# A change to a kernel

A Trainium2 kernel in raw Bass. Each change is traced through the code before it is run; then its result is given, and at the end why.

## The inputs

From the reference program:

~~~python
D_MODEL = 1024
BATCH = 1
SEQ = 512
DEPTH = 2
GRID_W = 64
CTX_LEN = 256
D_FF = 4 * D_MODEL
N_MOD = 6
MLA_HEADS = 8
QK_NOPE = 64
QK_ROPE = 32
QK_DIM = QK_NOPE + QK_ROPE
V_DIM = 64
MLA_WIDTH = MLA_HEADS * V_DIM
Q_LORA = 256
KV_LORA = 128
AXIS_DIM = QK_ROPE // 2
ROPE_THETA = 10000.0
Q_BLOCK = 128
SM_SCALE = 1.0 / math.sqrt(QK_DIM)
CONF_WIDTH = 256
CONF_K = 31
SC_WIDTH = 256
SC_K = 3
MIX_WIDTH = MLA_WIDTH + CONF_WIDTH + SC_WIDTH
Q_END = Q_LORA
KV_START = Q_END
KV_END = KV_START + KV_LORA
ROPE_END = KV_END + QK_ROPE
CONF_END = ROPE_END + 2 * CONF_WIDTH
IN_WIDTH = CONF_END + 3 * SC_WIDTH
EPS = 1e-6
DEPTH_2 = 1
HEAD_DIM = 64
ROPE_DIMS = HEAD_DIM // 4
ROPE_THETA_2 = 500000.0
NORM_EPS = 1e-6
NEG_INF = -1e30
NSA_HEADS = 8
NSA_KV_GROUPS = 2
NSA_Q_PER_KV = NSA_HEADS // NSA_KV_GROUPS
CMP_BLOCK = 32
CMP_STRIDE = 16
CMP_HIDDEN = 256
SLC_BLOCK = 64
SLC_TOPN = 16
FORCE_SCORE = 1e3
WIN = 512
NSA_QBLOCK = 64
DIL_PATTERNS = ((128, 1), (512, 4), (2048, 16))
def setup_inputs(seed=0):
    out = dict(first_inputs(seed))
    for name, value in second_inputs(seed + 1).items():
        if name != "x":
            out[name + "_2"] = value
    return out
def setup_inputs(seed=0):
    import zlib
    import numpy as np
    out = dict(_drawn_inputs(seed))
    spreads = {}
    factors = {'g_q': 4.124,
     'conf_dw_b': 3.534,
     'conf_ln_b': 4.733,
     'norm1_g_2': 4.546,
     'nsa_q_norm_2': 8.0,
     'nsa_k_norm_2': 8.0,
     'cmp_pe_k_2': 6.522,
     'dil_q_norm_2': 8.0,
     'dil_k_norm_2': 8.0,
     'cmp_pe_v_2': 6.922,
     'norm2_g_2': 8.0}
    for name, (base, spread) in spreads.items():
        noise = np.random.default_rng([zlib.crc32(name.encode()), seed]).standard_normal(out[name].shape)
        drawn = base * np.exp(spread * noise) if base else spread * noise
        out[name] = __import__('jax').numpy.asarray(drawn.astype(out[name].dtype))
    for name, factor in factors.items():
        out[name] = (out[name] * factor).astype(out[name].dtype)
    return out
~~~

## The kernel

This version passes the check below. Parts that the changes do not touch are left out, as marked.

~~~python
from contextlib import ExitStack
import numpy as np
import concourse.bass as bass
from concourse import mybir
ALU = mybir.AluOpType
ACT = mybir.ActivationFunctionType
AX = mybir.AxisListType
F32 = mybir.dt.float32
FR = mybir.dt.float32r
U32 = mybir.dt.uint32
EPS = 1e-6
NEG = -1e30
LAT = (0, 512)
MOMENTS = (0, 192, 512)
# ... lines 15 to 20 stand in the diff
C_N1, C_N2, C_QN, C_KN, C_DQ, C_DK = 0, 8, 16, 17, 20, 23
UW = 16 + 512 + 16 + 256 + 16
Z_KINDS = ["kv", "kr", "q0", "q1", "g0", "a0", "g1", "a1", "h0", "c0", "h1", "c1", "b0", "b1"]
Z2_KINDS = ["kvc0", "kvc1", "q0", "q1", "q2", "q3", "ks", "kw"]
NAT = [slice(128 * i, 128 * i + 128) for i in range(4)]
STRIDED = [slice(a, 512, 4) for a in range(4)]
PART_OF = {event: part for part, events in {
    "att_products": ("k_mm", "q_mm", "v_mm", "rot", "scores", "turned", "values", "pair", "turned_sums", "center"),
    "sparse_products": ("hid_mm", "hidt_mm", "kz_mm", "vcm_mm", "gate_mm", "bones", "rot2", "bs_mm", "bt_mm", "ns_mm", "nt_mm", "no_mm"),
# ... lines 30 to 36 stand in the diff
    "sparse_evicted": ("bs_exp", "ptc", "ns_exp", "ns_turned", "yn"),
    "dilated_evicted": ("mg", "ds_exp", "ds_turned", "yd"),
    "route_evicted": ("qp", "keys", "g_exp", "chosen", "g"),
    "mix_evicted": ("z_act", "m_hi", "y", "relu", "act_hi", "down0"),
    "peer_evicted": ("gelu", "w_hi", "pd0"),
# ... lines 42 to 48 stand in the diff
    "head_rows": ("rope_scaled", "rope_sin", "rope_cos", "rope_add", "blocks"),
    "sparse_rows": ("bs_masked", "bs_max", "bs_less", "bs_sum", "bs_recip", "bs_gate", "bs_gated", "bs_ready",
# ... lines 51 to 57 left out
class Signal:
    def __init__(self, sem, step):
        self.sem, self.step, self.value, self.at = sem, step, 0, {}
# ... lines 61 to 63 left out
class Engine:
    def __init__(self, k, e):
        self.k, self.e, self.seen, self.recent, self.split_to = k, e, {}, None, -1
    def wait_ge(self, name, key):
        if self.k.counting:
            return
        part = PART_OF.get(name, name)
        s = self.k.signals[part]
        value = s.at[name, key]
        if self.seen.get(part, 0) < value:
            self.seen[part] = value
            self.e.wait_ge(s.sem, value)
    def done(self, name, key, step=1):
        part = PART_OF.get(name, name)
        s = self.k.signals.get(part)
        if s is None:
            s = self.k.signals[part] = Signal(self.k.nc.alloc_semaphore(f"s_{part}"), step)
        s.value += step
        assert self.k.counting or s.at[name, key] == s.value, (name, key)
        s.at[name, key] = s.value
        if step == 1:
            self.recent = (name, key)
        return s.sem, step
# ... lines 87 to 94 left out
class Ring:
    def __init__(self, bufs):
        self.bufs, self.at = bufs, {}
        self.begin()
    def begin(self):
        self.free, self.held = [(i, ()) for i in range(len(self.bufs))], {}
    def take(self, eng, key, *ends):
        i, before = self.free.pop(0)
        for end in before:
            eng.wait_ge(*end)
        self.at[key] = self.bufs[i]
        if ends:
            self.free.append((i, ends))
        else:
            self.held[key] = i
        return self.bufs[i]
    def give(self, key, *ends):
        self.free.append((self.held.pop(key), ends))
    def of(self, key):
        return self.at.get(key, self.bufs[0])
class Linear:
    def __init__(self, name, nslab, K, ncol, segs, hh, hl, ready, ends, side=1, order=None):
        self.name, self.nslab, self.K, self.ncol, self.hh, self.hl = name, nslab, K, ncol, hh, hl
        self.segs = segs if callable(segs) else lambda c: segs
        self.ready, self.ends, self.side, self.order = ready, ends, side, order or list(range(K))
# ... lines 120 to 132 left out
class Room:
    def __init__(self, nc, at):
        self.nc, self.at = nc, at
    def tensor(self, name, shape, dt=F32):
# ... lines 137 to 139 left out
        t = self.nc.alloc_sbuf_tensor_at(name, shape, dt, offset=self.at)
        self.at += (size + 31) // 32 * 32
        return t
def memory(k, nc, io):
# ... lines 144 to 151 stand in the diff
    k.WKV = nc.alloc_sbuf_tensor_at("WKV", [128, 1024], F32, offset=base.at)
    k.td = [new(f"TD{i}", [128, 768]) for i in range(2)]
    k.rs = [new(f"RS{i}", [128, 768]) for i in range(2)]
    k.epsc = new("epsc", [128, 1])
    k.ident = new("ident", [128, 128])
    k.ones = new("ones", [128, 128])
# ... lines 158 to 162 left out
    k.cols = [new(f"cols{i}", [128, 165]) for i in range(2)]
    k.MODs = [new(f"MODs{i}", [128, 48, 2]) for i in range(2)]
    k.mrow = [new(f"mrow{i}", [128, 256]) for i in range(2)]
    k.csil = new("csil", [128, 48])
    k.AB = new("AB", [128, 6, 8, 2])
# ... lines 168 to 176 left out
    k.U = new("U", [128, 2, UW])
    k.CH = new("CH", [128, 2, UW])
    k.g2 = [new(f"G2{i}", [128, 768]) for i in range(2)]
    k.AHm = nc.alloc_sbuf_tensor_at("AHm", [128, 4, 768], FR, offset=r.at)
    k.ALm = nc.alloc_sbuf_tensor_at("ALm", [128, 4, 768], FR, offset=r.at + 12288)
# ... lines 182 to 189 stand in the diff
    k.V = new("V", [128, 6, 512])
    k.qr = [new(f"QR{i}", [96, 768]) for i in range(2)]
# ... lines 192 to 280 left out
def plan_slabs(k, io):
    plan = []
    mods = [[("mod", l, s) for s in range(25)] for l in range(2)]
    k.mods = {}
    def put(name, i, src):
        plan.append((name, i, True, src))
    def mod(m):
        if m[2] < 24:
            plan.append((m[0:2], m[2], False, io["w_mod"][m[1], m[2]]))
    def woven(name, n, src, rest, each):
        for i in range(n):
            put(name, i, src(i))
            now = [rest.pop(0) for _ in range(min(each(i), len(rest)))]
# ... lines 294 to 301 stand in the diff
        woven(("w_o", l), 4, lambda s: io["w_o"][l, s], rest, lambda s: 1)
        rest = mods[1] if l == 0 else []
        for g in range(8):
            woven(("up", l, g), 2, lambda s: io["w1"][l, 2 * g + s], rest, lambda s: min(g, 1))
            woven(("down", l, g), 2, lambda s: io["w2"][l, 2 * g + s], rest, lambda s: min(g, 1))
    def plain(name, n, src):
# ... lines 308 to 331 left out
    k.slab_of = {(name, i): n for n, (name, i, _, _) in enumerate(plan)}
    k.split_at = [n for n, p in enumerate(plan) if p[2]]
    k.ordinal = {n: i for i, n in enumerate(k.split_at)}
    k.slab_end = {}
def both(l):
    return [LAT, CTX] if l == 0 else [LAT]
def which(s0):
    return 0 if s0 < 512 else 1
def landed_slab(n):
# ... lines 341 to 371 stand in the diff
    if n >= len(k.plan) or not k.plan[n][2] or n <= act.split_to or n in quarters_of(k):
        return
# ... lines 374 to 381 stand in the diff
        return
# ... lines 383 to 399 stand in the diff
        p = k.psum.take(pe, ("mod", l, s))
        w = place_of(k, n)[:, :].rearrange("p (k n) -> p k n", k=8)
        pe.wait_ge("csil", 0)
        pe.wait_ge(*landed_slab(n))
        for kk in range(8):
            q = 32 * (kk % 4)
            mm = pe.e.matmul(p[q:q + 32, 0:256], k.csil[:, 2 * kk:2 * kk + 32], w[:, kk, :], start=(kk < 4), stop=(kk >= 4),
                             tile_position=(0, q))
        mm.then_inc(*pe.done("mod_mm", (l, s)))
    for q in mod_closes(l, s):
        tensor_mod_close(k, pe, l, q)
def tensor_mod_close(k, pe, l, s):
# ... lines 412 to 418 stand in the diff
    if s == 24:
        return
# ... lines 421 to 432 stand in the diff
        vector_mod_close(k, dve, l, q)
def vector_mod_close(k, dve, l, s):
    p, o = k.psum.of(("mod", l, s)), B_MOD + 2 * s
    dve.wait_ge("mod_col", (l, s))
    m = k.MODs[l][:, 2 * s:2 * s + 2, :]
    dve.e.tensor_reduce(m, p[:, 512:768].rearrange("p (c g r) -> p c r g", c=2, g=4)[:, :, 0:2, :], AX.X,
                        ALU.add).then_inc(*dve.done("mod_sum", (l, s)))
    dve.wait_ge("mod_sum", (l, s))
    dve.e.tensor_tensor(
        m, m, k.cols[l][:, o:o + 2].rearrange("p (c v) -> p c v", v=1).broadcast_to([128, 2, 2]),
        ALU.add).then_inc(*dve.done("mod_set", (l, s)))
def vector_scales(k, dve, l, dst, m, g, plus):
    dve.wait_ge("mod_set", (l, 4 * m + 3))
    for v in range(2):
        dve.e.scalar_tensor_tensor(k.AB[:, dst, :, v], k.MODs[l][:, 8 * m:8 * m + 8, v], plus, k.cols[l][:, g:g + 8],
                                   ALU.add, ALU.mult).then_inc(*dve.done("scale", (l, dst, v)))
def vector_scale_squares(k, dve, l, d):
# ... lines 450 to 456 stand in the diff
        out = {}
# ... lines 458 to 471 stand in the diff
                cs = slice(128 * (c % L.per), 128 * (c % L.per) + 128)
                for kk in part:
                    first, last = kk == L.order[0], kk == L.order[-1]
                    if n in quarters_of(k):
                        q = 4 * kk // L.K
                        pe.wait_ge("slab_lo", (n, q) if q < 3 else n)
                    pe.wait_ge(*L.ready(kk))
                    for (s0, sn) in L.segs(c):
                        o, z = out[c][:, s0:s0 + sn], slice(s0, s0 + sn)
                        pe.e.matmul(o, wh[:, kk, cs], L.hh[:, kk, z], start=first, stop=False)
                        pe.e.matmul(o, wh[:, kk, cs], L.hl[:, kk, z], start=False, stop=False)
# ... lines 483 to 488 stand in the diff
            tensor_mod(k, pe, *mods.pop(0)[1:])
def scalar_linear(k, act, L):
    for begun, g in L.groups():
        mods = [m for s in begun for m in k.mods[L.name, s]] + (mods if not begun else [])
        for s in begun:
            scalar_split(k, act, k.slab_of[L.name, s])
# ... lines 495 to 502 left out
def vector_linear(k, dve, L):
    for begun, g in L.groups():
        mods = [m for s in begun for m in k.mods[L.name, s]] + (mods if not begun else [])
# ... lines 506 to 515 left out
def scalar_square(k, act, name, c, src, a, b, squares=None):
    t = (squares or k.TA).take(act, (name, c), ("stat", (name, c)))
    act.e.activation(t[:, a:b], src[:, a:b], ACT.Square).then_inc(*act.done("square", (name, c)))
def scalar_square_summed(k, act, name, c, src, a, b):
    t = k.TA.take(act, (name, c), ("sq_sum", (name, c + 1)) if c < 6 else ("stat", (name, c)))
    act.e.activation(t[:, a:b], src[:, a:b], ACT.Square).then_inc(*act.done("square", (name, c)))
def vector_square_sum(k, dve, name, c, a, b):
    t, before = k.TA.of((name, c)), k.TA.of((name, c - 1))
    dve.wait_ge("square", (name, c))
    if c > 1:
        dve.wait_ge("sq_sum", (name, c - 1))
    dve.e.tensor_tensor(t[:, a:b], t[:, a:b], before[:, a:b], ALU.add).then_inc(*dve.done("sq_sum", (name, c)))
def tensor_stat_sum(k, pe, name, segs, ring=None):
    ring = ring or k.psum
    p = ring.take(pe, ("stat", name), ("rstd_ln", name))
    for c in (6, 7):
        t = k.TA.of((name, c))
        pe.wait_ge(*(("sq_sum", (name, 6)) if c == 6 else ("square", (name, 7))))
        for (s0, sn) in segs:
            mm = pe.e.matmul(p[:, s0:s0 + sn], k.ones[:, :], t[:, s0:s0 + sn], start=(c == 6), stop=(c == 7))
        mm.then_inc(*pe.done("stat", (name, c)))
def tensor_stat(k, pe, name, c, n, segs, ring=None, squares=None, keep=False):
    ring, squares = ring or k.psum, squares or k.TA
    if c == 0:
        ring.take(pe, ("stat", name))
    p, t = ring.of(("stat", name)), squares.of((name, c))
    pe.wait_ge("square", (name, c))
    for (s0, sn) in segs:
        mm = pe.e.matmul(p[:, s0:s0 + sn], k.ones[:, :], t[:, s0:s0 + sn], start=(c == 0), stop=(c == n - 1))
    mm.then_inc(*pe.done("stat", (name, c)))
    if c == n - 1 and not keep:
        ring.give(("stat", name), ("rstd_ln", name))
def scalar_rstd(k, act, name, n, D, segs, ring, *ends):
    scalar_rstd_log(k, act, name, n, D, segs, ring, *ends)
    scalar_rstd_root(k, act, name, segs)
def scalar_rstd_log(k, act, name, n, D, segs, ring, *ends):
    a, b = span(segs)
    p = ring.of(("stat", name))
    r = k.RS.take(act, name, *ends)
    act.wait_ge("stat", (name, n - 1))
    act.e.activation(r[:, a:b], p[:, a:b], ACT.Ln, bias=k.epsc[:, 0:1], scale=1.0 / D).then_inc(*act.done("rstd_ln", name))
def scalar_rstd_root(k, act, name, segs):
    a, b = span(segs)
# ... lines 559 to 566 stand in the diff
            act.wait_ge("norm_t", (name, c, s0))
            for end in free:
                act.wait_ge(*end)
            if shift:
                act.e.activation(hh[:, c, z], t[:, z], ACT.Identity, bias=shift(c, s0)).then_inc(
# ... lines 572 to 578 stand in the diff
            z = slice(s0, s0 + sn)
            b = shift(c, s0) if shift else 0.0
            dve.wait_ge("norm_hi", (name, c, s0))
            for end in free:
                dve.wait_ge(*end)
            i = dve.e.scalar_tensor_tensor(hl[:, c, z], t[:, z], b, hh[:, c, z].bitcast(F32), ALU.add, ALU.subtract)
# ... lines 585 to 597 stand in the diff
    return "norm_t", (name, n - 1, segs[-1][0])
def scalar_y_squares(k, act, y, d, c, segs):
    a, b = span(segs)
    act.wait_ge("scale", (y[1], d, 1))
    over = ("sq_sum", (y, c + 1)) if c < 6 and d == 1 else ("moments", (y, c))
    t = k.TA.take(act, ("yy", y, c), over)
    act.e.activation(t[:, a:b], k.Y[:, c, a:b], ACT.Square).then_inc(*act.done("square", ("yy", y, c)))
    if c < 7 and d == 1:
        t = k.RS.take(act, ("gy", y, c), over)
        for (s0, sn) in segs:
            z, v = slice(s0, s0 + sn), which(s0)
            i = act.e.activation(t[:, z], k.Y[:, c, z], ACT.Square, scale=k.AB[:, d, c, v:v + 1])
        i.then_inc(*act.done("square", ("gy", y, c)))
def vector_xy(k, dve, y, d, c, segs):
    dve.wait_ge("scale", (y[1], d, 1))
    t = k.TD.take(dve, ("xy", y, c), ("sq_sum", (y, c + 1)) if c < 6 else ("moments", (y, c)))
    for (s0, sn) in segs:
# ... lines 615 to 619 left out
    i.then_inc(*dve.done("xy", (y, c)))
def vector_sums(k, dve, y, c, a, b, all_three):
    sums = (("xy", k.TD), ("yy", k.TA), ("gy", k.RS))
    dve.wait_ge("xy", (y, c))
    if all_three:
        dve.wait_ge("square", ("yy", y, c))
        dve.wait_ge("square", ("gy", y, c))
    if c > 1:
        dve.wait_ge("sq_sum", (y, c - 1))
    for kind, ring in sums if all_three else sums[0:1]:
        t, before = ring.of((kind, y, c)), ring.of((kind, y, c - 1))
        i = dve.e.tensor_tensor(t[:, a:b], t[:, a:b], before[:, a:b], ALU.add)
    i.then_inc(*dve.done("sq_sum", (y, c)))
def tensor_moments(k, pe, y, d, l, segs):
    p = k.psum.take(pe, ("moments", y), ("summed", y))
    pe.wait_ge("scale_sq", (l, d))
    for c in (6, 7):
        if c == 6:
            pe.wait_ge("sq_sum", (y, 6))
        for m, o in enumerate(MOMENTS):
            if c == 7:
                pe.wait_ge(*(("xy", (y, 7)) if m == 2 else ("square", ("yy", y, 7))))
            src = k.TD.of(("xy", y, c)) if m == 2 else k.RS.of(("gy", y, 6)) if m == 1 and c == 6 else k.TA.of(("yy", y, c))
            for (s0, sn) in segs:
                v, n, z = which(s0), sn // 4, o + s0 // 4
                w = k.AB[:, (4 + d // 2, d)[m - 1], 7, v:v + 1].broadcast_to([128, 32]) if c == 7 and m > 0 else k.ones[:, 0:32]
                for q in range(4):
                    mm = pe.e.matmul(p[32 * q:32 * q + 32, z:z + n], w, src[:, s0 + n * q:s0 + n * q + n],
                                     start=(c == 6 and m != 1 and s0 == 0), stop=(c == 7 and m > 0 and s0 == segs[-1][0]),
                                     tile_position=(0, 32 * q))
        mm.then_inc(*pe.done("moments", (y, c)))
def tensor_moment(k, pe, y, l, c, segs):
    p = k.psum.of(("moments", y))
    pe.wait_ge("scale_sq", (l, 3))
    pe.wait_ge("square", ("yy", y, c))
    for m, o in enumerate(MOMENTS if c > 5 else MOMENTS[0:2]):
        if m == 2:
            pe.wait_ge(*(("sq_sum", (y, 6)) if c == 6 else ("xy", (y, 7))))
        src = (k.TD.of(("xy", y, c)) if m == 2 else k.TA.of(("yy", y, c)))
        for (s0, sn) in segs:
# ... lines 660 to 667 left out
def tensor_rows(k, pe, names, i, segs):
    p, t = k.psum.take(pe, ("rows", names[i]), ("rstd", names[i])), k.TA.of(("roots", names[0]))
    pe.wait_ge(("inverse1", "inverse2")[i], names[0])
    n, o = sum(sn for _, sn in segs) // 4, 192 * (1 - i)
    for q in range(4):
        mm = pe.e.matmul(p[:, 256 * q:256 * q + n], k.ident[:, 32 * q:32 * q + 1].broadcast_to([128, 128]), t[:, o:o + n],
                         start=True, stop=True)
    mm.then_inc(*pe.done("rows_mm", names[i]))
def scalar_roots(k, act, names, segs, slab, ss):
# ... lines 677 to 684 left out
    act.e.activation(t[:, 576:576 + n], ss[:, 0:n], ACT.Sqrt, bias=k.epsc[:, 0:1],
                     scale=1.0 / 1024).then_inc(*act.done("root2", y))
    for name in names:
        r = k.RS.take(act, name, norm_end(name, 8, segs))
        act.wait_ge("rows_mm", name)
        rows = k.psum.of(("rows", name))[:, :].rearrange("p (q n) -> p q n", q=4)
        for (s0, sn) in segs:
            i = act.e.activation(r[:, s0:s0 + sn].rearrange("p (q n) -> p q n", q=4), rows[:, :, s0 // 4:(s0 + sn) // 4], ACT.Copy)
        i.then_inc(*act.done("rstd", name))
def vector_roots(k, dve, names, segs, xx, ss):
# ... lines 695 to 704 left out
    dve.e.scalar_tensor_tensor(u, p[:, MOMENTS[2]:MOMENTS[2] + n], 2.0, u, ALU.mult, ALU.add).then_inc(*dve.done("gains", (y, 1)))
# ... lines 706 to 708 left out
    dve.e.tensor_tensor(ss[:, 0:n], u, xx[:, 0:n], ALU.add).then_inc(*dve.done("summed", y))
    dve.wait_ge("root2", y)
    dve.e.reciprocal(t[:, 0:n], t[:, 576:576 + n]).then_inc(*dve.done("inverse2", y))
def vector_add_norm_split(k, dve, names, slab, segs, gain, scale, shift, hh, hl, *free):
# ... lines 713 to 715 left out
    def low(c):
        u = k.TD.of((x, c))
        for (s0, sn) in segs:
            z = slice(s0, s0 + sn)
            dve.wait_ge("norm_hi", (x, c, s0))
            for end in free:
                dve.wait_ge(*end)
            i = dve.e.scalar_tensor_tensor(hl[:, c, z], u[:, z], shift(c, s0) if shift else 0.0, hh[:, c, z].bitcast(F32),
                                           ALU.add, ALU.subtract)
        i.then_inc(*dve.done("norm_lo", (x, c)))
    def scaled(c):
        t = k.TD.take(dve, (y, c), ("x_new", (y, c)))
        dve.wait_ge("rstd", y)
        for (s0, sn) in segs:
# ... lines 730 to 732 left out
    def added(c):
        dve.wait_ge("norm_t", (y, c, segs[-1][0]))
        dve.e.tensor_tensor(k.X[:, c, a:b], k.X[:, c, a:b], k.TD.of((y, c))[:, a:b], ALU.add).then_inc(
# ... lines 736 to 739 left out
    for c in range(8):
        u = k.TD.take(dve, (x, c), ("norm_lo", (x, c)))
        dve.wait_ge("rstd", x)
        dve.wait_ge("x_new", (y, c))
        for (s0, sn) in segs:
            z = slice(s0, s0 + sn)
            dve.e.scalar_tensor_tensor(u[:, z], k.X[:, c, z], scale(c, s0), rx[:, z], ALU.mult, ALU.mult).then_inc(
# ... lines 747 to 752 left out
def vector_norm_in_place(k, dve, name, src, segs, gain, key):
    a, b = span(segs)
    r = k.RS.of(name)
    dve.wait_ge("rstd", name)
# ... lines 757 to 759 left out
def sync_start(k, sp, io):
    sp.e.dma_start(k.X[:, :, 0:512], io["xT"]).then_inc(*sp.landed("x_lat"))
    sp.e.dma_start(k.X[:, :, 512:768], io["ctxT"]).then_inc(*sp.landed("x_ctx"))
def pool_start(k, pool, io):
    pool.e.dma_start(k.ident[:, :], io["ident"]).then_inc(*pool.landed("ident"))
    pool.e.dma_start(k.ones[:, :], io["ones"]).then_inc(*pool.landed("ones"))
    for i in range(2):
        pool.e.dma_start(k.cols[i][:, :], io["cols"][i]).then_inc(*pool.landed(f"cols{i}"))
# ... lines 768 to 772 left out
def vector_start(k, dve):
    dve.e.memset(k.epsc[:, :], EPS).then_inc(*dve.done("eps", 0))
    dve.e.memset(k.csil[:, :], 0.0).then_inc(*dve.done("csil_zeroed", 0))
    dve.wait_ge("eps", 0)
    for name in ("cols0", "cols1", "cols2", "cosM", "sinM", "x_lat", "x_ctx"):
# ... lines 778 to 788 stand in the diff
    act.wait_ge("cols1", 0)
# ... lines 790 to 823 stand in the diff
    return lambda c, s0: k.MODs[l][:, 8 * m + c, which(s0):which(s0) + 1]
def padded(buf, c, s0, sn):
# ... lines 826 to 829 left out
def z_linear(k, l):
    return Linear(("w_in", l), 7, 8, 256, lambda c: [LAT, CTX] if c < 2 else both(l), k.HH, k.HL,
# ... lines 832 to 838 stand in the diff
                tensor_stat(k, pe, ("qn", l), j, 2, segs, None, k.ZS)
        if c == 7:
# ... lines 841 to 843 left out
            pe.e.matmul(p[0:96, 0:512], k.rotM[:, :], k.KR[:, 0:512], start=True, stop=True).then_inc(*pe.done("rot", (l, "k")))
def scalar_z(k, act, l):
# ... lines 846 to 853 stand in the diff
        kind, p = Z_KINDS[c], k.psum.of((L.name, c))
        if kind[0] in "ac":
# ... lines 856 to 858 left out
        act.wait_ge("chunk", (L.name, c))
# ... lines 860 to 880 left out
        if kind == "g1":
            rows = [(("kvn", l), 128, [LAT, CTX], ("kv_normed", l)), (("qn", l), 256, both(l), ("q_normed", l))]
            for name, D, segs, end in rows:
                scalar_rstd_log(k, act, name, 1 if D == 128 else 2, D, segs, k.psum, end)
            for name, D, segs, end in rows:
                scalar_rstd_root(k, act, name, segs)
# ... lines 887 to 900 stand in the diff
    L = z_linear(k, l)
    for c in vector_linear(k, dve, L):
# ... lines 903 to 909 left out
        dve.wait_ge("chunk", (L.name, c))
        dve.wait_ge("z_act", (l, Z_KINDS[c - 1]))
        dve.wait_ge("zeroed", (l, 1))
        for (s0, sn) in L.segs(c):
# ... lines 914 to 942 left out
    scored, turned, outs, pairs, head, done = [], [], [], [], [], 0
# ... lines 944 to 997 left out
def tensor_att(k, pe, l):
    segs = both(l)
    if l == 0:
        tensor_mod_close(k, pe, 0, 21)
    for kind, u in att_order(l):
# ... lines 1003 to 1027 left out
        elif kind == "values":
# ... lines 1029 to 1034 left out
            for b in range(nb):
                for half in range(2):
                    t = nb * half + b
                    mm = pe.e.matmul(o[64 * half:64 * half + 64, q0:q0 + 128], k.V[:, k0 // 128 + t, 64 * h:64 * h + 64],
                                     ptb[:, 128 * t:128 * t + 128], start=(b == 0), stop=(b == nb - 1),
                                     tile_position=(0, 64 * half))
# ... lines 1041 to 1043 left out
        elif kind == "pair":
# ... lines 1045 to 1047 left out
            for (s0, sn) in segs:
                for half in range(2):
                    mm = pe.e.matmul(p[64 * half:64 * half + 64, s0:s0 + sn], k.fold[:, :],
                                     k.OT.of((l, 2 * u + half))[:, s0:s0 + sn], start=True, stop=True,
                                     tile_position=(0, 64 * half))
# ... lines 1053 to 1055 left out
            for q in range(nq):
                for half in range(2):
                    n = nq * (2 * u + half) + q
                    mm = pe.e.matmul(p[64 * half:64 * half + 64, 128 * q:128 * q + 128],
                                     k.MX[:, 1, n:n + 1].broadcast_to([128, 64]), k.ident[:, :], start=True, stop=True,
                                     tile_position=(0, 64 * half))
# ... lines 1062 to 1082 left out
    segs = both(l)
# ... lines 1084 to 1087 left out
        for (s0, sn) in (LAT, CTX):
# ... lines 1089 to 1094 left out
        for (s0, sn) in segs:
# ... lines 1096 to 1104 left out
def scalar_att(k, act, l):
    segs = both(l)
    a, b = span(segs)
    act.wait_ge(*z_linear(k, l).end)
    for kind, u in att_order(l):
# ... lines 1110 to 1112 left out
        elif kind == "head":
            h, part = u
# ... lines 1115 to 1121 left out
            elif part == 1:
                qb = k.QR.take(act, (l, h), end)
                act.wait_ge("q_mm", (l, h))
                act.e.activation(qb[:, a:b], k.psum.of(("qh", l, h))[0:96, a:b], ACT.Copy,
                                 scale=SM).then_inc(*act.done("q_head", (l, h)))
# ... lines 1127 to 1168 left out
    segs = both(l)
# ... lines 1170 to 1272 left out
    return k.slab_of[name, max(i for n, i in k.slab_of if n == name)] + 2
def tensor_mix(k, pe, l):
    segs = both(l)
# ... lines 1276 to 1294 left out
    segs = both(l)
# ... lines 1296 to 1298 left out
        for (s0, sn) in segs:
# ... lines 1300 to 1305 left out
    L = o_linear(k, l)
# ... lines 1307 to 1324 left out
        U = up_linear(k, l, g)
# ... lines 1326 to 1351 left out
    segs = both(l)
# ... lines 1353 to 1356 left out
        dve.e.tensor_copy(k.ACC[:, 0:192], k.td[1][:, 256:448]).then_inc(*dve.done("xx_kept", 1))
    for c in range(4, 8):
        for (s0, sn) in segs:
# ... lines 1360 to 1369 left out
    L = o_linear(k, l)
# ... lines 1371 to 1382 left out
        U = up_linear(k, l, g)
# ... lines 1384 to 1508 left out
        for kk in range(8):
# ... lines 1510 to 1539 left out
    L = z2_linear(k)
# ... lines 1541 to 1551 left out
        p, rows = k.psn.take(pe, "gates", ("gate", 0)), k.GIT
# ... lines 1553 to 1558 left out
    L = z2_linear(k)
# ... lines 1560 to 1599 left out
    L = z2_linear(k)
# ... lines 1601 to 1649 left out
    elif i in (5, 6):
# ... lines 1651 to 1672 left out
    elif i in (4, 5, 6):
# ... lines 1674 to 1689 left out
    elif i in (5, 6):
# ... lines 1691 to 1745 left out
        L = dqk_linear(k, hp)
# ... lines 1747 to 1963 left out
    L = mg_linear(k)
# ... lines 1965 to 2131 left out
    def low(c):
        dve.wait_ge("um_hi", c)
        dve.e.scalar_tensor_tensor(k.HL2[:, c, :], k.UP[:, c, :], 0.5, k.HH2[:, c, :].bitcast(F32), ALU.mult,
                                   ALU.subtract).then_inc(*dve.done("um_lo", c))
# ... lines 2136 to 2168 left out
    L = q_linear(k)
# ... lines 2170 to 2402 left out
def sync_early(k, sp, io):
    route = route_order()
    base = k.slab_of[("u", 0), 0]
# ... lines 2406 to 2461 left out
        L = p_linear(k, g)
# ... lines 2463 to 2475 left out
        L = p_linear(k, g)
# ... lines 2477 to 2515 left out
def sync_late(k, sp, io):
    for n in range(k.slab_of[("u", NPRE - 1), 0] + 5, len(k.plan)):
        sync_send(k, sp, n)
    for c in range(8):
        if c >= 4:
            sp.wait_ge(f"out{c % 4}", c - 4)
        sp.wait_ge("x_out", c)
        sp.e.dma_start(io["out"][:, c, :], k.X[:, c, 0:512]).then_inc(*sp.landed(f"out{c % 4}", c))
    for c in range(4, 8):
        sp.wait_ge(f"out{c % 4}", c)
# ... lines 2526 to 2564 left out
def pool_program(k, pool, io):
# ... lines 2566 to 2572 left out
    pool_queries(k, pool, io)
    pool_early(k, pool, io)
# ... lines 2575 to 2581 stand in the diff
    sync_early(k, sp, io)
    sync_late(k, sp, io)
def rings(k):
    k.rings = []
    def ring(bufs):
        k.rings.append(Ring(bufs))
        return k.rings[-1]
    k.psum = ring(k.ps)
    k.psw, k.psn = ring(k.ps[0:2]), ring([p[:, z:z + 512] for p in k.ps[2:4] for z in (0, 512)])
    k.TA, k.TD, k.RS = ring(k.ta), ring(k.td), ring(k.rs)
# ... lines 2592 to 2599 left out
def build(nc, io):
# ... lines 2601 to 2605 left out
    for k.counting in (True, False):
        for ring in k.rings:
# ... lines 2608 to 2611 left out
        pe, act, dve, pool, sp = engines = [Engine(k, e) for e in queues]
# ... lines 2613 to 2674 left out
def lay_out(a):
# ... lines 2676 to 2682 left out
    cols = []
# ... lines 2684 to 2686 left out
        cols.append(np.concatenate([columns(a[n][l]) for n in ("g_pre_mix", "g_post_mix", "g_pre_mlp", "g_post_mlp", "g_q", "g_kv",
                                                              "conf_dw_b", "conf_ln_g", "conf_ln_b", "g_branch")]
                                   + [cw, sw, columns(a["b_mod"][l])], 1))
# ... lines 2690 to 2699 left out
    order = (ch(256) + list(range(320, 416)) + list(range(320, 352)) + ch(0) + ch(128)
# ... lines 2701 to 2710 left out
    order = half(512) + half(640) + half(576) + half(704)
# ... lines 2712 to 2767 left out
~~~

## The check

Each version is built for the chip and then run in the instruction-level simulator with its race detector on. The run must end, and the outputs must be finite and agree with the reference within bounds. A version can fail by a data race, a semaphore race, a deadlock, NaN or inf, wrong values, a read of memory that it has not written, or a refusal by the build. The simulator fills memory that was never written with NaN and refuses most reads of bytes that still belong to an earlier tile. The race detector takes semaphore waits and drains, with what follows from them, as order. Queue order serves between TensorE's matmuls and transposes, except in the row-tile case below; on another engine it does not order a compute instruction's write after an earlier compute instruction's read, whatever the distance. It also counts as data races, when nothing orders them, two engines on one PSUM bank and 32-partition quadrant, reads included; two matmuls from different row tiles of one tiling mode into one bank and quadrant; and two Pool instructions in which different Q7 cores both read or both write the same 16 partitions, the cores being counted from each operand's start partition. A wait on an engine's compute instruction covers its earlier compute instructions. Most reads of SBUF or PSUM bytes last written under another tensor's name are refused, padding included.

## Change 1, to the kernel above

~~~diff
--- before.py
+++ after.py
@@ -15,6 +15,7 @@
 CTX = (512, 256)
 SLAB = 2048
 NPRE = 22
+FIRST = (0, 4, 1, 5, 2, 6, 3, 7)
 SM = 1.0 / float(np.sqrt(np.float64(96)))
 G_PRE, G_POST, G_PRE2, G_POST2, G_Q, G_KV, DW_B, LN_G, LN_B, G_BR, CW, SW, B_MOD = (
     0, 8, 16, 24, 32, 34, 35, 37, 39, 41, 49, 111, 117)
@@ -30,7 +31,7 @@
     "dilated_products": ("ds_mm", "dt_mm", "do_mm"),
     "route_products": ("keys_mm", "chosen_mm", "g_mm"),
     "mod_products": ("mod_mm", "mod_col"),
-    "rms_rows": ("square", "rstd_ln", "xx", "rstd", "root1", "root2"),
+    "rms_rows": ("square", "rstd_ln", "xx", "roots", "rstd", "root1", "root2"),
     "sums": ("moments", "rows_mm"),
     "att_evicted": ("k_head", "q_head", "v", "p_exp", "p_turned", "o_out", "sum_rows", "silu"),
     "heads_evicted": ("kvc", "rope_raw", "rope_sq", "rope_ln", "rope_rstd", "vsw", "gate_rows", "gate", "dv", "hid_rows", "hid", "kz", "vcm"),
@@ -42,7 +43,7 @@
     "merge_evicted": ("y_hi", "um_hi"),
     "zeros": ("eps", "csil_zeroed", "fold", "zeroed", "kv_zeroed", "pc_zeroed", "kd_zeroed"),
     "scaled": ("scale", "scale_sq", "gains", "cols_scaled", "mod_sum", "mod_set"),
-    "normed": ("norm_t", "norm_lo", "x_new", "sq_sum", "xy", "inverse1", "inverse2", "summed", "xx_kept", "kv_normed", "q_normed", "branch"),
+    "normed": ("x_sq", "norm_t", "norm_lo", "x_new", "sq_sum", "xy", "inverse1", "inverse2", "summed", "xx_kept", "kv_normed", "q_normed", "branch"),
     "convolved": ("tap", "conv", "centered", "conf_normed"),
     "att_rows": ("row_max", "recip", "o_scaled", "rope_s", "rope_c", "roped", "kr_copy"),
     "mix_rows": ("z_dve", "m_lo", "relu_sq", "act_lo", "down"),
@@ -144,8 +145,10 @@
     base = Room(nc, (nc.sbuf_base + 63) // 64 * 64)
     new = base.tensor
     k.X = new("X", [128, 8, 768])
+    y_at = base.at
     k.Y = new("Y", [128, 8, 768])
     k.stage = [new(f"stage{i}", [128, SLAB]) for i in range(2)]
+    at = base.at
     k.WH = [new(f"WH{i}", [128, SLAB], FR) for i in range(2)]
     k.WL = [new(f"WL{i}", [128, SLAB], FR) for i in range(2)]
     k.ta = [new(f"TA{i}", [128, 768]) for i in range(2)]
@@ -182,8 +185,8 @@
     h = Room(nc, z.at)
     k.HH = h.tensor("HH", [128, 8, 768], FR)
     k.HL = h.tensor("HL", [128, 8, 768], FR)
-    k.first = k.stage + [nc.alloc_sbuf_tensor_at(f"first{n}", [128, SLAB], F32, offset=z.at + 8192 * (n - 2))
-                         for n in range(2, 8)]
+    homes = [at + 8192, at + 24576] + [y_at + 8192 * i for i in range(3)] + [r.at + 8192 * i for i in range(3)]
+    k.first = [nc.alloc_sbuf_tensor_at(f"first{n}", [128, SLAB], F32, offset=o) for n, o in enumerate(homes)]
     new = Room(nc, z.at).tensor
     k.WQ = new("WQ", [128, 2, 768])
     k.tda = [new(f"TDa{i}", [96, 512]) for i in range(2)]
@@ -294,8 +297,8 @@
             k.mods[name, i] = now
             for m in now:
                 mod(m)
-    for m in mods[0][0:8]:
-        mod(m)
+    for s in FIRST:
+        mod(mods[0][s])
     for l in range(2):
         rest = mods[0][8:] if l == 0 else []
         woven(("w_in", l), 7, lambda s: io["w_in"][l, s], rest, lambda s: 2)
@@ -341,31 +344,31 @@
     return f"first{n}" if n < 8 else f"slab{n % 2}", n
 def place_of(k, n):
     return k.first[n] if n < 8 else k.stage[n % 2]
+def buffer_free(k, o):
+    return ("chunk", k.slab_end[k.split_at[o - 2]]) if o >= 2 else ("mod_mm", (0, FIRST[1]))
 def sync_send(k, sp, n):
     if n >= len(k.plan):
         return
     name, i, split, src = k.plan[n]
-    if n in (8, 9):
-        sp.wait_ge("mod_mm", (0, n - 8))
-    elif n >= 10:
+    if n >= 10:
         if k.plan[n - 2][2]:
             sp.wait_ge("slab_lo", n - 2)
         else:
             sp.wait_ge("mod_mm", k.plan[n - 2][0][1:] + (k.plan[n - 2][1],))
     sp.e.dma_start(place_of(k, n)[:, 0:src.shape[-1]], src).then_inc(*sp.landed(*landed_slab(n)))
 def quarters_of(k):
-    return [k.slab_of[name] for name in ((("down", 0, 0), 0), (("down", 1, 0), 0), (("w_in", 1), 2), ("win2", 2))]
+    return [k.slab_of[name] for name in ((("w_in", 0), 0), (("down", 0, 0), 0), (("down", 1, 0), 0), (("w_in", 1), 2), ("win2", 2))]
 def scalar_split_quarter(k, act, n, i):
     act.split_to = n
     o, z = k.ordinal[n], slice(512 * i, 512 * i + 512)
     act.wait_ge(*landed_slab(n))
-    act.wait_ge("chunk", k.slab_end[k.split_at[o - 2]])
+    act.wait_ge(*buffer_free(k, o))
     act.e.activation(k.WH[o % 2][:, z], k.stage[n % 2][:, z], ACT.Copy).then_inc(*act.done("slab_hi", (n, i)))
 def vector_split_quarter(k, dve, n, i):
     dve.split_to = n
     o, z = k.ordinal[n], slice(512 * i, 512 * i + 512)
     dve.wait_ge("slab_hi", (n, i))
-    dve.wait_ge("chunk", k.slab_end[k.split_at[o - 2]])
+    dve.wait_ge(*buffer_free(k, o))
     dve.e.tensor_tensor(k.WL[o % 2][:, z], k.stage[n % 2][:, z], k.WH[o % 2][:, z].bitcast(F32),
                         ALU.subtract).then_inc(*dve.done("slab_lo", n if i == 3 else (n, i)))
 def scalar_split(k, act, n):
@@ -374,8 +377,7 @@
     act.split_to = n
     w, o = k.plan[n][3].shape[-1], k.ordinal[n]
     act.wait_ge(*landed_slab(n))
-    if o >= 2:
-        act.wait_ge("chunk", k.slab_end[k.split_at[o - 2]])
+    act.wait_ge(*buffer_free(k, o))
     act.e.activation(k.WH[o % 2][:, 0:w], k.stage[n % 2][:, 0:w], ACT.Copy).then_inc(*act.done("slab_hi", n))
 def vector_split(k, dve, n):
     if n >= len(k.plan) or not k.plan[n][2] or n <= dve.split_to or n in quarters_of(k):
@@ -383,17 +385,16 @@
     dve.split_to = n
     w, o = k.plan[n][3].shape[-1], k.ordinal[n]
     dve.wait_ge("slab_hi", n)
-    if o >= 2:
-        dve.wait_ge("chunk", k.slab_end[k.split_at[o - 2]])
+    dve.wait_ge(*buffer_free(k, o))
     dve.e.tensor_tensor(k.WL[o % 2][:, 0:w], k.stage[n % 2][:, 0:w], k.WH[o % 2][:, 0:w].bitcast(F32),
                         ALU.subtract).then_inc(*dve.done("slab_lo", n))
 def split_views(k, n, K):
     i, w = k.ordinal[n] % 2, k.plan[n][3].shape[-1]
     return (k.WH[i][:, 0:w].rearrange("p (k n) -> p k n", k=K), k.WL[i][:, 0:w].rearrange("p (k n) -> p k n", k=K))
 def mod_closes(l, s):
-    if s == 0 or (l, s) in ((0, 8), (0, 22)):
-        return []
-    return [6, 7] if (l, s) == (0, 7) else [s - 1]
+    return [] if s == 0 or (l, s) == (0, 22) or (l == 0 and s <= 8) else [s - 1]
+def mod_turn(l, s):
+    return FIRST.index(s) if l == 0 and s < 8 else s
 def tensor_mod(k, pe, l, s):
     if s < 24:
         n = k.slab_of[("mod", l), s]
@@ -412,7 +413,7 @@
     p = k.psum.of(("mod", l, s))
     pe.wait_ge("mod_row", (l, s))
     for j in range(2):
-        mm = pe.e.transpose(p[:, 512 + 128 * j:640 + 128 * j], k.mrow[s % 2][:, 128 * j:128 * j + 128], k.ident[:, :])
+        mm = pe.e.transpose(p[:, 512 + 128 * j:640 + 128 * j], k.mrow[mod_turn(l, s) % 2][:, 128 * j:128 * j + 128], k.ident[:, :])
     mm.then_inc(*pe.done("mod_col", (l, s)))
     k.psum.give(("mod", l, s), ("mod_set", (l, s)))
 def scalar_mod(k, act, l, s):
@@ -421,12 +422,12 @@
     scalar_split(k, act, k.slab_of[("mod", l), s] + 1)
     p = k.psum.of(("mod", l, s))
     act.wait_ge("mod_mm", (l, s))
-    if (l, s) >= (0, 2):
-        act.wait_ge("mod_col", (l, s - 2) if s >= 2 else (l - 1, s + 22))
-    act.e.activation(k.mrow[s % 2][:, :], p[:, 0:256], ACT.Copy).then_inc(*act.done("mod_row", (l, s)))
+    i = mod_turn(l, s)
+    if (l, i) >= (0, 2):
+        before = (l, i - 2) if i >= 2 else (l - 1, i + 22)
+        act.wait_ge("mod_col", (0, FIRST[before[1]]) if before < (0, 8) else before)
+    act.e.activation(k.mrow[mod_turn(l, s) % 2][:, :], p[:, 0:256], ACT.Copy).then_inc(*act.done("mod_row", (l, s)))
 def vector_mod(k, dve, l, s):
-    if (l, s) == (0, 6):
-        vector_split(k, dve, 8)
     if s < 24:
         vector_split(k, dve, k.slab_of[("mod", l), s] + 1)
     for q in mod_closes(l, s):
@@ -450,7 +451,7 @@
     dve.wait_ge("scale", (l, d, 1))
     dve.e.tensor_tensor(k.AB[:, 4 + d // 2, :, :], k.AB[:, d, :, :], k.AB[:, d, :, :], ALU.mult).then_inc(
         *dve.done("scale_sq", (l, d)))
-def tensor_linear(k, pe, L, ring=None):
+def tensor_linear(k, pe, L, ring=None, between=None):
     ring = ring or k.psum
     for begun, g in L.groups():
         mods = [m for s in begun for m in k.mods[L.name, s]] + (mods if not begun else [])
@@ -458,14 +459,16 @@
         each = len(g) > 1 and (L.K == 8 or len(g) == 4)
         parts = [L.order] if len(g) == 1 else [[kk] for kk in L.order] if each else [L.order[:-1], L.order[-1:]]
         for part in parts:
-            if len(g) == 2 and len(part) == 1 and part[0] == L.order[L.K // 2]:
+            if between and g[0] == 0:
+                between(k, pe, part[0])
+            if len(g) == 2 and len(part) == 1 and part[0] == L.order[6 if between else L.K // 2]:
                 while mods:
                     tensor_mod(k, pe, *mods.pop(0)[1:])
             for c in g:
                 n = k.slab_of[L.name, c // L.per]
                 wh, wl = split_views(k, n, L.K)
                 if c not in out:
-                    out[c] = ring.take(pe, (L.name, c), *L.ends(c))
+                    out[c] = ring.take(pe, (L.name, c), *(() if between and g[0] == 0 else L.ends(c)))
                 if n not in quarters_of(k):
                     pe.wait_ge("slab_lo", n)
                 k.slab_end[n] = (L.name, c)
@@ -483,6 +486,8 @@
                         mm = pe.e.matmul(o, wl[:, kk, cs], L.hh[:, kk, z], start=False, stop=last)
                 if kk == L.order[-1]:
                     mm.then_inc(*pe.done("chunk", (L.name, c)))
+                    if between and g[0] == 0:
+                        ring.give((L.name, c), *L.ends(c))
         for c in g:
             yield c
         while mods:
@@ -559,8 +564,10 @@
     r = k.RS.of(name)
     act.wait_ge("rstd_ln", name)
     act.e.activation(r[:, a:b], r[:, a:b], ACT.Exp, scale=-0.5).then_inc(*act.done("rstd", name))
-def scalar_norm_split(k, act, name, n, segs, shift, hh, *free):
+def scalar_norm_split(k, act, name, n, segs, shift, hh, *free, between=None):
     for c in range(n):
+        if between:
+            between(k, act, c)
         for (s0, sn) in segs:
             z = slice(s0, s0 + sn)
             t = k.TD.of((name, c))
@@ -572,7 +579,7 @@
                     *act.done("norm_hi", (name, c, s0)))
             else:
                 act.e.activation(hh[:, c, z], t[:, z], ACT.Copy).then_inc(*act.done("norm_hi", (name, c, s0)))
-def vector_norm_split(k, dve, name, src, segs, scale, shift, hh, hl, *free):
+def vector_norm_split(k, dve, name, src, segs, scale, shift, hh, hl, *free, between=None):
     def low(c):
         t = k.TD.of((name, c))
         for (s0, sn) in segs:
@@ -585,13 +592,17 @@
         i.then_inc(*dve.done("norm_lo", (name, c)))
     r = k.RS.of(name)
     for c, s in enumerate(src):
+        early = between and c > 0 and c % 2 == 0
+        if early:
+            low(c - 1)
+            between(k, dve, c)
         t = k.TD.take(dve, (name, c), ("norm_lo", (name, c)))
         dve.wait_ge("rstd", name)
         for (s0, sn) in segs:
             z = slice(s0, s0 + sn)
             dve.e.scalar_tensor_tensor(t[:, z], s[:, z], scale(c, s0), r[:, z], ALU.mult, ALU.mult).then_inc(
                 *dve.done("norm_t", (name, c, s0)))
-        if c > 0:
+        if c > 0 and not early:
             low(c - 1)
     low(len(src) - 1)
 def norm_end(name, n, segs):
@@ -778,11 +789,27 @@
         dve.wait_ge(name, 0)
     dve.wait_ge("ident", 0)
     dve.e.tensor_tensor(k.fold[:, :], k.ident[:, 0:64], k.ident[:, 64:128], ALU.add).then_inc(*dve.done("fold", 0))
-    for t in (k.U, k.CH):
-        op = dve.e.memset(t[:, :, :], 0.0)
-    op.then_inc(*dve.done("zeroed", (0, 1)))
-    for s in range(8):
-        vector_mod(k, dve, 0, s)
+    for c in range(1, 8, 2):
+        t = k.TD.take(dve, ("x_sq", c), ("stat", (("x", 0), c)))
+        dve.e.tensor_tensor(t[:, :], k.X[:, c, :], k.X[:, c, :], ALU.mult).then_inc(*dve.done("x_sq", c))
+    vector_first_pair(k, dve, 0)
+    for i in range(2):
+        vector_split_quarter(k, dve, 8, i)
+def vector_first_pair(k, dve, j):
+    z = slice(2 * j, 2 * j + 2)
+    for s in (j, 4 + j):
+        vector_mod_close(k, dve, 0, s)
+    dve.wait_ge("mod_set", (0, 4 + j))
+    for v in range(2):
+        op = dve.e.scalar_tensor_tensor(k.AB[:, 0, z, v], k.MODs[0][:, 8 + 2 * j:10 + 2 * j, v], 1.0,
+                                        k.cols[0][:, G_PRE + 2 * j:G_PRE + 2 * j + 2], ALU.add, ALU.mult)
+    op.then_inc(*dve.done("scale", (0, 0, j)))
+def vector_first(k, dve, c):
+    if c == 2:
+        for i in (2, 3):
+            vector_split_quarter(k, dve, 8, i)
+    vector_first_pair(k, dve, c // 2)
+    dve.wait_ge("scale", (0, 0, c // 2))
 def scalar_start(k, act):
     act.wait_ge("eps", 0)
     act.wait_ge("cols0", 0)
@@ -790,34 +817,70 @@
     act.wait_ge("cT", 0)
     act.wait_ge("csil_zeroed", 0)
     act.e.activation(k.csil[:, 0:16], k.cT[:, :, :].rearrange("p k v -> p (k v)"), ACT.Silu).then_inc(*act.done("csil", 0))
+    act.e.preload_act_table_set("natural_log")
     act.wait_ge("x_lat", 0)
     act.wait_ge("x_ctx", 0)
-    for c in range(8):
+    for c in range(0, 8, 2):
         scalar_square(k, act, ("x", 0), c, k.X[:, c, :], 0, 768)
-        if c % 2 == 1:
-            scalar_mod(k, act, 0, c // 2)
-    scalar_rstd(k, act, ("x", 0), 8, 1024, [LAT, CTX], k.psum, norm_end(("x", 0), 8, [LAT, CTX]))
+    p = k.psum.of(("stat", ("x", 0)))
+    t, r = k.RS.take(act, "xx", ("xx_kept", 0)), k.RS.take(act, ("x", 0), norm_end(("x", 0), 8, [LAT, CTX]))
+    act.wait_ge("stat", (("x", 0), 7))
+    act.e.activation(t[:, 192:384], p[:, 0:192], ACT.Ln, bias=k.epsc[:, 0:1], scale=1.0 / 1024).then_inc(
+        *act.done("rstd_ln", ("x", 0)))
+    act.wait_ge("rstd_ln", ("x", 0))
+    act.e.activation(t[:, 192:384], t[:, 192:384], ACT.Exp, scale=-0.5).then_inc(*act.done("roots", 0))
+    scalar_mod(k, act, 0, 0)
     scalar_mod(k, act, 0, 4)
-    r, p = k.RS.take(act, "xx", ("xx_kept", 0)), k.psum.of(("stat", ("x", 0)))
+    act.wait_ge("rows_mm", ("x", 0))
+    rows = k.psum.of(("rows", ("x", 0)))[:, :].rearrange("p (q n) -> p q n", q=4)
     for (s0, sn) in (LAT, CTX):
-        for q in range(4):
-            z, n = slice(32 * q, 32 * q + 32), sn // 4
-            i = act.e.activation(r[z, s0 // 4:s0 // 4 + n], p[z, s0 + n * q:s0 + n * q + n], ACT.Copy)
-    i.then_inc(*act.done("xx", 0))
-    scalar_mod(k, act, 0, 5)
-    scalar_split(k, act, 8)
-    for s in (6, 7):
+        i = act.e.activation(r[:, s0:s0 + sn].rearrange("p (q n) -> p q n", q=4), rows[:, :, s0 // 4:(s0 + sn) // 4], ACT.Copy)
+    i.then_inc(*act.done("rstd", ("x", 0)))
+    for i in range(2):
+        scalar_split_quarter(k, act, 8, i)
+    act.e.activation(t[:, 0:192], p[:, 0:192], ACT.Copy).then_inc(*act.done("xx", 0))
+def scalar_first(k, act, c):
+    if c == 2:
+        for i in (2, 3):
+            scalar_split_quarter(k, act, 8, i)
+    for s in ((), (1,), (5, 2), (6,), (3,), (7,), (), ())[c]:
         scalar_mod(k, act, 0, s)
+    act.wait_ge("mod_set", (0, c // 2))
 def tensor_start(k, pe):
+    name = ("x", 0)
     pe.wait_ge("ident", 0)
     pe.wait_ge("ones", 0)
+    p = k.psum.take(pe, ("stat", name))
     for c in range(8):
-        tensor_stat(k, pe, ("x", 0), c, 8, [LAT, CTX], keep=True)
-        if c % 2 == 1:
-            tensor_mod(k, pe, 0, c // 2)
-    for s in range(4, 8):
+        t = k.TD.of(("x_sq", c)) if c % 2 else k.TA.of((name, c))
+        pe.wait_ge(*(("x_sq", c) if c % 2 else ("square", (name, c))))
+        for (s0, sn) in (LAT, CTX):
+            n, z = sn // 4, s0 // 4
+            for q in range(4):
+                mm = pe.e.matmul(p[32 * q:32 * q + 32, z:z + n], k.ones[:, 0:32], t[:, s0 + n * q:s0 + n * q + n],
+                                 start=(c == 0 and s0 == 0), stop=(c == 7 and s0 > 0), tile_position=(0, 32 * q))
+        mm.then_inc(*pe.done("stat", (name, c)))
+    for s in (0, 4):
         tensor_mod(k, pe, 0, s)
-    k.psum.give(("stat", ("x", 0)), ("xx", 0))
+    for s in (0, 4):
+        tensor_mod_close(k, pe, 0, s)
+    k.psum.give(("stat", name), ("xx", 0))
+    p = k.psum.take(pe, ("rows", name), ("rstd", name))
+    pe.wait_ge("roots", 0)
+    for q in range(4):
+        mm = pe.e.matmul(p[:, 256 * q:256 * q + 192], k.ident[:, 32 * q:32 * q + 1].broadcast_to([128, 128]),
+                         k.RS.of("xx")[:, 192:384], start=True, stop=True)
+    mm.then_inc(*pe.done("rows_mm", name))
+    tensor_mod(k, pe, 0, 1)
+    tensor_mod_close(k, pe, 0, 1)
+    tensor_mod(k, pe, 0, 5)
+def tensor_first(k, pe, kk):
+    closed = {1: 5, 2: 2, 3: 6, 4: 3, 5: 7}
+    begun = {1: 2, 2: 6, 3: 3, 4: 7}
+    if kk in closed:
+        tensor_mod_close(k, pe, 0, closed[kk])
+    if kk in begun:
+        tensor_mod(k, pe, 0, begun[kk])
 def gain_of(k, d):
     return lambda c, s0: k.AB[:, d, c, which(s0):which(s0) + 1]
 def shift_of(k, l, m):
@@ -832,7 +895,7 @@
                   lambda kk: ("norm_lo", (("x", l), kk)), lambda c: [z_event(l, Z_KINDS[c])], 4 if l else 2)
 def tensor_z(k, pe, l):
     segs = both(l)
-    for c in tensor_linear(k, pe, z_linear(k, l)):
+    for c in tensor_linear(k, pe, z_linear(k, l), None, None if l else tensor_first):
         if c == 6:
             tensor_stat(k, pe, ("kvn", l), 0, 1, [LAT, CTX], None, k.ZS)
             for j in range(2):
@@ -846,8 +909,7 @@
     if l == 1:
         act.wait_end("layer0", "pe")
     else:
-        act.wait_ge("mod_set", (0, 7))
-        scalar_norm_split(k, act, ("x", 0), 8, [LAT, CTX], shift_of(k, 0, 0), k.HH)
+        scalar_norm_split(k, act, ("x", 0), 8, [LAT, CTX], shift_of(k, 0, 0), k.HH, between=scalar_first)
     L = z_linear(k, l)
     for c in scalar_linear(k, act, L):
         a, b = span(L.segs(c))
@@ -887,14 +949,13 @@
 def vector_z(k, dve, l):
     if l == 1:
         dve.wait_end("layer0", "pe", "act")
-        dve.e.memset(k.U[:, :, :], 0.0).then_inc(*dve.done("zeroed", (l, 0)))
-        dve.e.memset(k.CH[:, :, :], 0.0).then_inc(*dve.done("zeroed", (l, 1)))
+    else:
+        dve.wait_ge("scale", (0, 0, 0))
+        vector_norm_split(k, dve, ("x", 0), [k.X[:, c, :] for c in range(8)], [LAT, CTX], gain_of(k, 0), shift_of(k, 0, 0),
+                          k.HH, k.HL, between=vector_first)
+    for i, t in enumerate((k.U, k.CH)):
+        dve.e.memset(t[:, :, :], 0.0).then_inc(*dve.done("zeroed", (l, i)))
     if l == 0:
-        vector_scales(k, dve, 0, 0, 1, G_PRE, 1.0)
-        dve.wait_ge("scale", (0, 0, 1))
-        dve.wait_ge("mod_set", (0, 7))
-        vector_norm_split(k, dve, ("x", 0), [k.X[:, c, :] for c in range(8)], [LAT, CTX], gain_of(k, 0), shift_of(k, 0, 0),
-                          k.HH, k.HL)
         dve.wait_ge("xx", 0)
         dve.wait_ge("norm_lo", (("x", 0), 7))
         dve.e.tensor_copy(k.td[1][:, 256:448], k.RS.of("xx")[:, 0:192]).then_inc(*dve.done("xx_kept", 0))
@@ -2575,7 +2636,7 @@
     pool_late(k, pool, io)
 def sync_program(k, sp, io):
     sync_start(k, sp, io)
-    for n in (0, 1, 2, 3, 4, 5, 8, 6, 7):
+    for n in (0, 1, 8, 2, 3, 4, 5, 6, 7):
         sync_send(k, sp, n)
     for n in range(9, k.slab_of[("u", 0), 0] + 3):
         sync_send(k, sp, n)
~~~

### Trace

1. Hunks in order.
   - `FIRST` is a permutation of the first eight mod slabs.
   - `PART_OF` gains `roots` (ACT) and `x_sq` (DVE).
   - `memory`: `first0..7` move onto WH1, WL1, Y and the bytes at `r.at`.
   - The plan orders the mods by FIRST. `buffer_free` is new. `sync_send` drops the waits of slabs 8 and 9. Slab 8 is split in quarters.
   - `mod_closes` and `mod_turn` change the closes and the `mrow` parity.
   - `tensor_linear`, `scalar_norm_split` and `vector_norm_split` gain `between`, and chunks 0 and 1 become held PSUM slots.
   - The start programs: odd squares on DVE in TD, statistics in column tiles, roots on [128,192], rows spread by PE, pairs of scale and shift.
   - `vector_z`: the U and CH memsets come after the norm. The slab sends are reordered.

2. Space. With WH0 at `at`, each weight buffer being 2048*4 = 8192 bytes, WH1 is at+8192, WL0 at+16384, WL1 at+24576. So first0 = WH1 and first1 = WL1. Y is 8*768*4 = 24576 = 3*8192, exactly first2..4. AHm and ALm are 12288 each, so first5..7 fill exactly their 24576 bytes. No growth.

3. Does a weight split overwrite first0 or first1 too soon? The plan gives n=0 to s=0 and n=1 to s=4. Ordinal 1 is slab 11 (8 is w_in 0; 9 and 10 are mods). Both engines run `buffer_free(k, 1)`, which waits `mod_mm (0,4)`. The Trainium skill's TensorE page says matmuls complete in program order, so s=0 is read as well. Closed.

4. Do U and CH overlap first5..7? The allocation lines between are left out. Suppose they do: the memsets follow `vector_first(6)`, whose close of 7 waits `mod_col (0,7)`, after mod_mm of 6, 3 and 7 on PE. Any z-chunk output follows a chunk wait, later still on PE. HH at `z.at` is read by up products while AHm feeds down products, so those regions have to be disjoint. Closed as far as printed lines go.

5. Slabs. Slab 8 goes to stage0 and 9 to stage1, neither used before now, so the removed waits guarded nothing that remains. Slab 10 waits `slab_lo 8`, posted by quarter 3. Slab 11 waits mod_mm (0,8). Each quarter is 512 columns = two kk of 256; `q = 4 * kk // 8` gives 0,0,1,1,2,2,3,3. `scalar_linear` skips slab 8, being in `quarters_of`; mod s=7 is n=7 and its +1 split is skipped likewise.

6. Statistic. For each q, start is set at c=0, s0=0 only, clearing quadrant q of bank 0. CTX at c=0 finds clear bits at columns 128:192 and overwrites. M=32 fills the quadrant, so no stray bits. Column tiles are disjoint quadrants with one full row tile. ACT reads 0:192 after `stat 7`. Every read byte is written.

7. Rows. `ident[:, 32q]` as stationary copies row 32q of xx[:,192:384] to all partitions at 256q, within bank q//2. The row holds tokens s0+n*q at columns s0//4. ACT reads `rows[:, :, 0:128]` and `[128:192]`, written to r with n=128 and 64. Indices agree. A second start in a bank clears bits, not data. xx at columns 0:192 has the old quadrant layout and does not touch the bytes PE reads.

8. TA, TD, RS. Even squares use TA0, TA1, TA0, TA1. `x_sq` uses TD0, TD1, TD0, TD1 with `stat` ends. Then norm c=0 is TD0 after stat 5 and c=7 is TD1. The fixed `k.td[1][:, 256:448]` write still follows `norm_lo 7`. RS: xx is rs0, x is rs1; rs0's next take waits `xx_kept`, and ACT has waited `rows_mm`. `k.RS.of("xx")` on PE, traced before ACT, resolves from the counting pass since `begin` keeps `at`.

9. PSUM ring A,B,C,D. stat A; mod0 B; mod4 C; both closed; free D,B,C,A(xx). rows D. mod1 B (mod_set 0), closed. mod5 C (mod_set 4). Chunk 0 A waits xx, chunk 1 D waits rstd, both held. kk=1: close 5, mod2 B (mod_set 1). kk=2: close 2, mod6 C. kk=3: close 6, mod3 B. kk=4: close 3, mod7 C. kk=5: close 7. kk=6: mod8 B (mod_set 3), mod9 C (mod_set 7), close 8. A and D are given after their last matmul. Would the old append-at-take break here? Yes, hence the held form. The free list is never empty. The body of `groups()` is left out; group [0,1] is inferred from side 2 and the pair branch.

10. Deadlock in the start? PE rows wait `roots`, which ACT posts before mods 0 and 4. PE closes 0 and 4 wait mod_row 0 and 4, which ACT issues before its `rows_mm` wait. DVE pair 0 needs only those. ACT quarters 0,1 need slab 8 and mod_mm (0,4). PE close 1 waits mod_row 1, from ACT's c=1, after norm hi of c=0; that needs rstd and scale (0,0,0). All reachable.

11. Deadlock in the interleave?
   - c=2: ACT quarters, mod 5 (mm already issued), then mod 2, whose mm is at PE kk=1 after close 5 and needs mod_set 1. DVE does low(1), quarters, close 1, then close 5. PE reached kk=1 through norm_lo 0, issued at DVE c=1.
   - c=3: ACT mod 6 needs PE kk=2, which needs norm_lo 1, mod_row 2 and mod_set 5. Present.
   - c=4: ACT mod 3 needs kk=3: norm_lo 2 (DVE c=3), mod_row 6, mod_set 2. DVE pair 2 does low(3), close 2, then close 6, posted at kk=3 before mod 3. Present.
   - c=5: ACT mod 7 needs kk=4: norm_lo 3, mod_row 3, mod_set 6. Present.
   - c=6: DVE close 7 needs kk=5, which needs norm_lo 4 from DVE c=5. Present. ACT waits mod_set 3.
   - kk=6: mod 9 needs slab 10, freed by slab_lo 8; close 8 needs mod_row 8 from ACT after its norm. ACT needs only norm_t 6 and 7 from DVE. No cycle.

12. `mrow`. Turns of 0,4,1,5,2,6,3,7 are 0..7. s=5: turn 3 waits mod_col of FIRST[1]=4. s=7: turn 7 waits FIRST[5]=6. s=8 maps (0,6) to 3, the last user of mrow0. s=9 maps to 7. PE transposes the same parity.

13. Pair operands. `MODs[:, 8+2j:10+2j, v]`, `cols` and `AB[:, 0, z, v]` are all [128,2]. DVE waits mod_set (0,4+j), covering j. ACT waits `mod_set (0, c//2)` for its shift. `vector_first` waits scale of the pair, so the same-engine read-after-write the VectorE page warns of has its semaphore.

14. Zeros. ACT lost the implicit cover that mod_set gave over `zeroed`. DVE waits `("zeroed", (l, 1))` explicitly, and that key is still posted. ACT's lines there are left out; at l=1 the memsets already came after the layer started, so a writer there would need its own wait.

15. `preload_act_table_set("natural_log")` is an unseen builder call; the Trainium skill's ScalarE page names a set with ln and exp, and says the back end loads before each activation that needs one. It alters no data. A refusal cannot be ruled out from the printed lines.

16. Weighing: no fault found. The riskiest new access is slab 11's split into WH1/WL1 over first0/first1, closed by `("mod_mm", (0, FIRST[1]))`; next is the U/CH memset, closed by the wait on `mod_col (0,7)`. Residual risk lies in left-out allocations and the preload call. The forecast is that the version passes.

Verdict before the run: it passes the check (chance of passing: 83 in 100).

### Result

The version passed the check. It also gave the right result on a Trainium2 chip.

## Why change 1 passed

A near version read memory that it had not written, or went out of bounds:

~~~text
RuntimeError: Attempt to read data for sbuf tensor TD1_61 (id: 18) accessed memory that's uninitialized
~~~

From that version to this one (the hunks that bear on the fault; 5 others are left out):

~~~diff
--- before.py
+++ after.py
@@ -787,9 +790,6 @@
     dve.wait_ge("ident", 0)
     dve.e.tensor_tensor(k.fold[:, :], k.ident[:, 0:64], k.ident[:, 64:128], ALU.add).then_inc(*dve.done("fold", 0))
-    for t in (k.U, k.CH):
-        op = dve.e.memset(t[:, :, :], 0.0)
-    op.then_inc(*dve.done("zeroed", (0, 1)))
     for c in range(1, 8, 2):
-        t = k.TD.take(dve, (("x", 0), c), ("stat", (("x", 0), c)))
+        t = k.TD.take(dve, ("x_sq", c), ("stat", (("x", 0), c)))
         dve.e.tensor_tensor(t[:, :], k.X[:, c, :], k.X[:, c, :], ALU.mult).then_inc(*dve.done("x_sq", c))
     vector_first_pair(k, dve, 0)
@@ -853,5 +853,5 @@
     p = k.psum.take(pe, ("stat", name))
     for c in range(8):
-        t = (k.TD if c % 2 else k.TA).of((name, c))
+        t = k.TD.of(("x_sq", c)) if c % 2 else k.TA.of((name, c))
         pe.wait_ge(*(("x_sq", c) if c % 2 else ("square", (name, c))))
         for (s0, sn) in (LAT, CTX):
~~~

The easiest place to break was the ring lookup for the odd squares. `Ring.of` returns `self.at.get(key, ...)`, and `begin` does not clear `at`, so a reader traced before its writer gets the last slot that the counting pass stored under that key. This comes from the code.

This version takes the squares as `k.TD.take(dve, ("x_sq", c), ...)` and reads `k.TD.of(("x_sq", c))`. That key has only one take per c. The squares for c = 1, 3, 5, 7 get TD0, TD1, TD0, TD1, and TensorE reads the same slots.

The near version used `(("x", 0), c)` for the squares, the key that `vector_norm_split` also takes. The norm's later takes give c = 0 to TD0 and c = 1 to TD1, so every odd c is left at TD1. TensorE then waits for `x_sq` 1, which wrote TD0, and reads TD1, which `x_sq` 3 has yet to write. The message names TD1 and uninitialized memory. It does not name the reader, so the c = 1 matmul is the likely one.

Other risks close too. `buffer_free` waits for the `mod_mm` of FIRST[1] before a split can write over first1. Chunks 0 and 1 hold their PSUM slots until their last matmul.

The trace in hindsight. The forecast was right. Step 8 decided it: it gave `x_sq` the slots TD0, TD1, TD0, TD1 and noted that `begin` keeps `at`. It did not say that the separate key is what makes the TD lookup right.

Step 9 is false in "The free list is never empty". With A and D held, mod8 on B and mod9 on C leave it empty until close 8 gives B back. It is never empty at a take.

Steps 4 and 14 rested on left-out lines, step 9 on the unseen `groups()`, and step 15 on an unseen builder call. The pass settles that the build accepts the preload, and that the simulator finds no fault in the overlays or the interleave. The chip run gave the right result as well.

To carry over. When a change adds a second use of a ring whose lookup table survives the counting pass, check that no two takes share a key, and work out which slot a reader traced before its writer resolves to.
